# A change to a kernel

A Trainium2 kernel in raw Bass. Each change is traced through the code before it is run; then its result is given, and at the end why.

## The inputs

From the reference program:

~~~python
D_MODEL = 1024
BATCH = 1
SEQ = 512
DEPTH = 2
EPS_RMS = 1e-6
EPS_LN = 1e-5
W_CONV = D_MODEL
CONV_K = 31
W_POOL = D_MODEL
POOL_WINDOWS = (2, 4, 8, 16)
POOL_GROUPS = len(POOL_WINDOWS)
POOL_GW = W_POOL // POOL_GROUPS
W_EVEN_IN = 3 * W_CONV + 2 * W_POOL
W_EVEN_MIX = W_CONV + W_POOL
LRU_HEADS = 12
LRU_HD = 128
W_LRU = LRU_HEADS * LRU_HD
LRU_CONV_K = 4
LRU_C = 8.0
N_EVEN = (DEPTH + 1) // 2
N_ODD = DEPTH // 2
N_A_LAYERS = DEPTH // 2
N_B_LAYERS = DEPTH - N_A_LAYERS
SSM_GROUP = 16
SSM_GROUPS = D_MODEL // SSM_GROUP
SSM_STATE = 64
SSM_CHUNK = 128
DT_MIN = 1e-3
DT_MAX = 1e-1
HEAD_DIM = 64
N_HEADS = D_MODEL // HEAD_DIM
N_KV_HEADS = N_HEADS // 4
GQA_GROUP = N_HEADS // N_KV_HEADS
WINDOW = 128
ATTN_BLOCK = 128
ROPE_THETA = 500000.0
ROT_DIM = HEAD_DIM // 4
D_FF = 4 * D_MODEL
PLE_DIM = 256
RMS_EPS = 1e-6
NEG_INF = -1e30
_drawn_inputs = setup_inputs
def setup_inputs(seed=0):
    out = dict(first_inputs(seed))
    for name, value in second_inputs(seed + 1).items():
        if name != "x":
            out[name + "_2"] = value
    return out
def setup_inputs(seed=0):
    import zlib
    import numpy as np
    out = dict(_drawn_inputs(seed))
    spreads = {}
    factors = {'norm_even': 4.147,
     'conv_a_b': 8.0,
     'ln_a_g': 8.0,
     'ln_a_b': 8.0,
     'pool_b': 8.0,
     'norm_odd': 6.184,
     'b_rg': 8.0,
     'b_ig': 8.0,
     'norm_mix_2': 6.611,
     'ssm_lambda_re_2': 64.0,
     'ssm_log_dt_2': 2.714,
     'ssm_b_re_2': 3.684,
     'ssm_b_im_2': 3.704,
     'ssm_c_re_2': 3.753,
     'ssm_c_im_2': 3.718,
     'kv_norm_2': 8.0,
     'attn_sinks_2': 24.665,
     'norm_ple_2': 8.0,
     'norm_final_2': 7.99}
    for name, (base, spread) in spreads.items():
        noise = np.random.default_rng([zlib.crc32(name.encode()), seed]).standard_normal(out[name].shape)
        drawn = base * np.exp(spread * noise) if base else spread * noise
        out[name] = __import__('jax').numpy.asarray(drawn.astype(out[name].dtype))
    for name, factor in factors.items():
        out[name] = (out[name] * factor).astype(out[name].dtype)
    return out
~~~

## The kernel

This version passes the check below. Parts that the changes do not touch are left out, as marked.

~~~python
import itertools
import math
from collections import deque
from contextlib import ExitStack
import numpy as np
import concourse.bass as bass
from concourse import mybir
F32 = mybir.dt.float32
F32R = mybir.dt.float32r
ALU = mybir.AluOpType
ACT = mybir.ActivationFunctionType
AX = mybir.AxisListType
T = 512
PI = math.pi
TWO_PI_HI = 6.28125
TWO_PI_MID = float(np.float32(2 * PI - 6.28125))
TWO_PI_LO = float(np.float32(2 * PI - 6.28125 - TWO_PI_MID))
ROUND = 12582912.0
VECS = [
    ("norm_even", 8), ("conv_a_w", 31 * 8), ("conv_a_b", 8), ("ln_a_g", 8), ("ln_a_b", 8),
    ("pool_b", 8), ("pool_scale", 8), ("norm_odd", 8), ("conv_c_w", 4 * 12), ("conv_c_b", 12),
    ("b_rg", 12), ("b_ig", 12), ("lru_lambda", 12), ("final_norm", 8), ("norm_mix", 16),
    ("ssm_d", 8), ("kv_norm", 8), ("norm_mlp", 16), ("norm_ple", 16), ("norm_final", 8),
    ("sinks", 16),
]
VCOL = {}
_at = 0
for _n, _c in VECS:
# ... lines 29 to 36 stand in the diff
NSP = 96
EVEN = ("G0 A0 G1 A1 B0 B1 B2 B3 G2 A2 G3 A3 S0 S1 S2 S3 P0 B4 B5 G4 A4 G5 A5 B6 S4 B7 S5 S6 S7 "
        "G6 A6 G7 A7 P1 F0 F1 F2 F3 F4 F5 F6 F7 K0 K1 K2 K3 K4 K5 K6 K7 O0 O1 O2 O3 O4 O5 O6 O7").split()
ODD = ("X0 X1 X2 X3 X4 R0 X5 X6 X7 X8 X9 X10 X11 R1 G0 G1 G2 G3 G4 G5 R2 G6 G7 G8 G9 G10 G11 "
       "O0 O1 O2 O3 O4 O5 O6 O7 Q0 Q1 Q2 Q3").split()
EVEN = [(x[0], int(x[1:])) for x in EVEN]
ODD = [(x[0], int(x[1:])) for x in ODD]
EVEN_UNIT = {
    "G": lambda c: ("in_even", 0, 8 + c), "A": lambda c: ("in_even", 0, c), "B": lambda c: ("in_even", 0, 24 + c),
    "F": lambda c: ("in_even", 0, 16 + c), "S": lambda c: ("in_even", 0, 32 + c), "P": lambda h: ("pool", 0, h),
    "K": lambda n: ("out_even", 1, n), "O": lambda n: ("out_even", 0, n),
}
ODD_UNIT = {
    "X": lambda h: ("in_odd", 0, h), "R": lambda g: ("rgig", 0, g), "G": lambda h: ("in_odd", 0, 12 + h),
    "O": lambda n: ("out_odd", 0, n), "Q": lambda n: ("out_odd4", 0, n),
}
MLP = [("up", 0), ("up", 1), ("down", 0), ("up", 2), ("down", 1), ("up", 3), ("down", 2), ("down", 3)]
def mlp_units(l):
    return [(f"up{l}", 0, 8 * q + c) if p == "up" else (f"down{l}", q, c) for p, q in MLP for c in range(8)]
CONV_AT = [4, 14, 24, 34]
TAPS = 6
PARAMETERS = 12
PX_AT = {c: c for c in range(8)}
FILL = {0: (24, 0), **{n: (4, 8) for n in range(11, 17)}, 17: (0, 14)}
FILLED = {0: ("wq", 0, 4), 2: ("wq", 0, 5), 4: ("wq", 0, 6), 6: ("wq", 0, 7), 8: ("proj1", 0, 0), 10: ("proj1", 0, 1),
          12: ("woa", 0, 0), 14: ("woa", 0, 1), 16: ("woa", 0, 2)}
ROT_AT = {0: 3, 1: 4, 3: 5, 5: 6, 7: 7}
PJ_END = {6: (0,), 7: (1, 2), 8: (3, 4), 9: (5, 6), 10: (7,)}
def att_units():
    out = [("wk", 0, 0), ("wk", 0, 1), ("wv", 0, 0), ("wv", 0, 1)] + [("wq", 0, n) for n in range(8)]
# ... lines 67 to 71 left out
IDX = {what: i for i, what in enumerate(ORDER)}
# ... lines 73 to 84 left out
    def inc(self, name, key, by=1):
        s = self.sem(name)
        self.count[name] += by
        assert (name, key) not in self.value, (name, key)
        self.value[name, key] = self.count[name]
        return s, by
    def at(self, name, key):
        s = self.sem(name)
        assert self.known is None or (name, key) in self.known, (name, key)
        return s, self.known[name, key] if self.known else 1
class Banks:
    def __init__(self, aps):
        self.queue, self.bank = deque((ap, None) for ap in aps), {}
    def take(self, key, freed_by):
        ap, before = self.queue.popleft()
        self.queue.append((ap, freed_by if isinstance(freed_by, tuple) else (freed_by, key)))
        self.bank[key] = ap
        return ap, before
    def add(self, ap, before):
        self.queue.append((ap, before))
def program(nc, ctx, known, D):
    m = Signals(nc, ctx, known)
    inc, at = m.inc, m.at
# ... lines 108 to 110 left out
    RAW = sb("RAW", [128, NR, 1024])
    sb("pad0", [128, 16])
    WH = sb("WH", [128, NS, 1024], F32R)
    WL = sb("WL", [128, NS, 1024], F32R)
    VE = sb("VE", [128, NV])
    CO = sb("CO", [128, NCC])
    MEAN = sb("MEAN", [128, 128])
    NT = 9
    TMP = sb("TMP", [128, NT, 576])
    RS = sb("RS", [128, 2, T])
    SM = sb("SM", [128, 16])
    SP4 = sb("SP4", [128, 2, 12])
    SM2 = sb("SM2", [128, 25])
    G12 = sb("G12", [128, 8])
    MG = sb("MG", [128, 8, 2])
    sb("pad1", [128, 48])
    sub = ExitStack()
    COS, SIN = sb("COS", [128, 8, 4, 128], F32, sub), sb("SIN", [128, 8, 4, 128], F32, sub)
    sub.close()
    P0h, P0l = sb("P0h", [128, 8, T], F32R), sb("P0l", [128, 8, T], F32R)
    ACC = sb("ACC", [128, T])
    SPA = sb("SPA", [128, NSP])
    PW = sb("PW", [128, 2, 5, 32])
    SW = sb("SW", [128, 12, 32])
    FT = sb("FT", [128, 2, 32])
    psum = [ctx.enter_context(nc.psum_tensor(f"B{i}", [128, 512], F32)) for i in range(8)]
# ... lines 137 to 143 stand in the diff
    scope = ExitStack()
    sub = ExitStack()
    E1hf, E1lf, E2hf, E2lf = (sb(n, [128, 8, T], F32, sub) for n in ("E1hf", "E1lf", "E2hf", "E2lf"))
    sub.close()
    E1h, E1l = sb("E1h", [128, 8, T], F32R, scope), sb("E1l", [128, 8, T], F32R, scope)
    E2h, E2l = sb("E2h", [128, 8, T], F32R, scope), sb("E2l", [128, 8, T], F32R, scope)
    UP = sb("UP", [128, 8, 30 + T], F32, scope)
    LS = sb("LS", [128, T], F32, scope)
    AG = sb("AG", [128, 8, T], F32, scope)
    scope.close()
    ssm_tables = ExitStack()
    SPT = sb("SPT", [128, NSC], F32, ssm_tables)
    BB = sb("BB", [128, 2, 32, 16], F32, ssm_tables)
    sb("pad3", [128, 32], F32, ssm_tables)
    scope = ExitStack()
    Yh, Yl = sb("Yh", [128, 12, T], F32R, scope), sb("Yl", [128, 12, T], F32R, scope)
    XP = sb("XP", [128, 2, 3 + T], F32, scope)
    XC = [sb("XC", [128, 7, T], F32, scope)]
    GT = sb("GT", [128, 4, T], F32, scope)
    IX = sb("IX", [128, 8, T], F32, scope)
    scope.close()
    scope = ExitStack()
    CA = sb("CA", [128, 3, 2, 4, 5, 32], F32, scope)
    sb("gap0", [128, 256], F32, scope)
    U4 = sb("U4", [128, 4, 4, 128], F32, scope)
    BX = sb("BX", [128, 2, 32, 32], F32, scope)
# ... lines 170 to 183 left out
    RO = sb("RO", [128, 2, T], F32, scope)
# ... lines 185 to 192 left out
    RP = sb("RP", [128, 4, T], F32, sub)
# ... lines 194 to 237 left out
    def linear(pe, what, xh, xl, chunks, freed_by, ready=None, between={}, first=False):
        i = IDX[what]
        wh, wl = weights(i)
        b, before = banks.take(what, freed_by)
        if before:
            pe.wait_ge(*at(*before))
        pe.wait_ge(*at("w_hi" if first or not ready else "w_lo", i))
        chunks = list(chunks)
        ws = {c: slice(n * 128, n * 128 + 128) for n, c in enumerate(chunks)}
        def product(w, x, c, start=False, stop=False):
            return pe.matmul(b[:, :], w[:, ws[c]], x[:, c, :], start=start, stop=stop)
        for n, c in enumerate(chunks):
            if ready:
                pe.wait_ge(*at("x_hi", (ready, c)))
            product(wh, xh, c, start=n == 0)
            if first:
                pe.matmul(CB[0][:, 0:128], MEAN[:, :], MEAN[:, :], start=True, stop=True)
                if n:
                    pe.wait_ge(*at("x_lo", (ready, chunks[n - 1])))
                    product(wh, xl, chunks[n - 1])
            elif ready:
                product(wl, xh, c)
            else:
                product(wh, xl, c)
            if n in between:
                between[n]()
        if first:
            pe.wait_ge(*at("x_lo", (ready, chunks[-1])))
            product(wh, xl, chunks[-1])
        if first or not ready:
            pe.wait_ge(*at("w_lo", i))
        for c in chunks:
            if ready and not first:
                pe.wait_ge(*at("x_lo", (ready, c)))
                last = product(wh, xl, c, stop=c == chunks[-1])
            else:
                last = product(wl, xh, c, stop=c == chunks[-1])
        last.then_inc(*inc("unit", what))
# ... lines 276 to 299 left out
    def stat_sums(pe, k, fast=False, pool=banks):
        b, before = pool.take(("sums", k), "stat_ms")
# ... lines 302 to 307 left out
        for j in range(4):
            for i, x in enumerate(sums):
# ... lines 310 to 319 left out
    def stat_spread(pe, k, pool=banks):
        b, before = pool.take(("spread", k), "ln_n" if k == "ln" else "rs")
# ... lines 322 to 324 left out
        for j in range(4):
            last = pe.transpose(b[:, j * 128:j * 128 + 128], SM[:, 8 + j:9 + j].to_broadcast([128, 128]), ident)
        last.then_inc(*inc("stat_spread", k))
    NORMS = ["even", "ln", "odd", "final", "mix", "mlp0", "ple0", "att", "mlp1", "ple1", "out"]
    def rs(k):
        return RS[:, NORMS.index(k) % 2, :]
# ... lines 331 to 345 left out
    def add_to_h(dve, what, n, key, before=None):
# ... lines 347 to 352 left out
    def sp_start(sp):
# ... lines 354 to 360 left out
        sp.dma_start(CO[:, :], D["consts"]).then_inc(*inc("ld_consts", 0, 16))
# ... lines 362 to 365 left out
    def pe_even(pe):
# ... lines 367 to 369 left out
        for n, (kind, c) in enumerate(EVEN):
            what = even_what(n)
            if kind in "GABFS":
                linear(pe, what, P0h, P0l, range(8), "evac_d", "even" if n == 0 else None,
                       {2: {5: lambda: stat_sums(pe, "even", True)}, 3: {5: lambda: spread_even(pe)}}.get(n, {}), n == 0)
            elif kind == "P":
# ... lines 376 to 378 left out
                for g in range(2):
                    for j in range(2):
                        o = 4 * c + 2 * g + j
                        b, before = banks.take(("yb", o), "evac_d")
# ... lines 383 to 392 left out
            elif kind == "K":
                linear(pe, what, E1h, E1l, range(8), "h", "yb" if c == 0 else None,
                       {2: {4: lambda: ln_mean(pe)},
                        4: {1: lambda: stat_sums(pe, "ln", True), 7: lambda: stat_spread(pe, "ln")}}.get(c, {}))
            else:
                linear(pe, what, E2h, E2l, range(8), "h", "ya" if c == 0 else None)
    def ln_mean(pe):
        b, before = banks.take("mean", "ln_sub")
# ... lines 401 to 406 left out
    def act_even(act):
# ... lines 408 to 410 left out
        for c in range(8):
            act.wait_ge(*at(f"ld_h{c}", c))
            split_hi(act, "even", c, P0h[:, c, :], H[:, c, :], vec("norm_even", c))
# ... lines 414 to 428 left out
        for n in range(len(EVEN) + 3):
# ... lines 430 to 438 left out
            if n + 1 in CONV_AT:
                conv_first(act, CONV_AT.index(n + 1))
    def conv_first(act, p):
        for c in (2 * p, 2 * p + 1):
            act.wait_ge(*at("evac_d", ("in_even", 0, c)))
# ... lines 444 to 448 left out
    def act_even_follow(act, n, s):
        kind, c = EVEN[n]
        what = even_what(n)
        if kind == "G" and s == 0:
            act.wait_ge(*at("evac_d", what))
# ... lines 454 to 457 left out
        elif kind == "S" and s == 0:
            act.wait_ge(*at("evac_d", what))
            act.activation(E1hf[:, c, :], E1hf[:, c, :], ACT.Silu).then_inc(*inc("b_silu", c))
        elif kind == "P" and s == 1:
            for o in range(4 * c, 4 * c + 4):
                act.wait_ge(*at("evac_d", ("yb", o)))
                split_hi(act, "yb", o, E1h[:, o, :], E1lf[:, o, :], vec("pool_scale", o))
        elif kind == "F" and s == 0:
            act.wait_ge(*at("evac_d", what))
# ... lines 467 to 469 left out
        elif kind == "O" and s == 0:
            norm_in_act(act, "odd", c, [("odd", P0h, vec("norm_odd", c))], what)
# ... lines 472 to 477 left out
    def act_ln(act, n):
        for i in range(9):
# ... lines 480 to 488 left out
            if i in (1, 3, 6):
                highs(act, n + 4 + (1, 3, 6).index(i))
    def norm_in_act(act, k, c, outs, h_key, fast=False):
        act.wait_ge(*at("h", h_key))
        for key, dst, g in outs:
# ... lines 494 to 503 left out
    def dve_even(dve):
# ... lines 505 to 510 left out
        for c in range(8):
            split_lo_scaled(dve, "even", c, P0l[:, c, :], H[:, c, :], vec("norm_even", c), P0h[:, c, :])
# ... lines 513 to 534 left out
    def dve_even_follow(dve, n, s, parameters):
        kind, c = EVEN[n]
        what = even_what(n)
        if kind == "G" and s == 0:
            if c > 1:
                dve.wait_ge(*at("evac_d", ("in_even", 0, c - 2)))
            scaled(dve, tmp(2 + c % 2), what, "even").then_inc(*inc("evac_d", what))
        elif kind == "A" and s == 0:
            dve.wait_ge(*at("unit", what))
            dve.wait_ge(*at("glu_sig", c))
            dve.tensor_tensor(chunk(c), banks.bank[what][:, :], tmp(2 + c % 2), ALU.mult).then_inc(*inc("evac_d", what))
        elif kind == "B" and s == 0:
# ... lines 547 to 550 left out
            scaled(dve, TMP[:, 4 + c % 2, 16:16 + T], what, "even").then_inc(*inc("evac_d", what))
# ... lines 552 to 556 left out
        elif kind == "S" and s == 0:
            scaled(dve, E1hf[:, c, :], what, "even").then_inc(*inc("evac_d", what))
        elif kind == "P" and s == 0:
            for o in range(4 * c, 4 * c + 4):
                dve.wait_ge(*at("unit", what if o % 4 == 3 else ("yb", o)))
                dve.wait_ge(*at("b_silu", o))
                dve.scalar_tensor_tensor(E1lf[:, o, :], banks.bank["yb", o][:, :], vec("pool_b", o), E1hf[:, o, :],
                                         ALU.add, ALU.mult).then_inc(*inc("evac_d", ("yb", o)))
# ... lines 565 to 567 left out
        elif kind == "F" and s == 0:
            scaled(dve, AG[:, c, :], what, "even").then_inc(*inc("evac_d", what))
# ... lines 570 to 605 left out
        elif kind == "O" and s == 1:
            split_lo_scaled(dve, "odd", c, P0l[:, c, :], H[:, c, :], vec("norm_odd", c), P0h[:, c, :])
    def what_k(n):
        return ("out_even", 1, n)
    def pool_even(pool):
# ... lines 611 to 618 left out
        for n in range(len(EVEN) + 3):
# ... lines 620 to 630 left out
            if n in CONV_AT[1:]:
                conv_sums(pool, CONV_AT.index(n) - 1)
# ... lines 633 to 639 left out
    def pool_even_follow(pool, n, s):
# ... lines 641 to 649 left out
        elif kind == "B" and s == 0:
            g = c // 2
            src = 4 + c % 2
            pool.wait_ge(*at("evac_d", what))
# ... lines 654 to 667 left out
            pool.tensor_tensor(f, f, CO[:, CC["cnt"] + 16 * g:CC["cnt"] + 16 * g + 16], ALU.mult).then_inc(*inc("win", c))
# ... lines 669 to 677 left out
    rbanks.bank = banks.bank
    def pe_odd(pe):
        for _ in range(2):
            rbanks.queue.append(banks.queue.popleft())
        for n, (kind, c) in enumerate(ODD):
# ... lines 683 to 685 left out
            if kind in "XG":
                linear(pe, what, P0h, P0l, range(8), ("x_lo", ("xc" if kind == "X" else "y", c)), "odd" if n == 0 else None)
            elif kind == "O":
                if c == 0:
                    banks.queue.extend(rbanks.queue)
                linear(pe, what, Yh, Yl, range(8), "h", "y" if c == 0 else None)
            elif kind == "R":
                pe.wait_ge(*at("w_lo", i))
                for h in range(4 * c, 4 * c + 4):
                    pe.wait_ge(*at("x_lo", ("xc", h)))
                    for j, r in enumerate("ri"):
                        b, before = rbanks.take((r, h), "evac_a")
# ... lines 698 to 701 left out
            else:
# ... lines 703 to 708 left out
                for j in range(2):
                    b, before = banks.take(("q4", 2 * c + j), "h")
# ... lines 711 to 959 left out
    def act_params(act, part):
# ... lines 961 to 968 left out
        else:
            which = {2: 3, 3: 4}[part]
            act.wait_ge(*at("par", ("angle", which)))
            act.activation(sw(which), sw(5 + which), ACT.Sin).then_inc(*inc("par_a", ("sin", which)))
    def dve_params(dve):
# ... lines 974 to 988 left out
        def cmul(o, x, y, t):
            for i, (p, q) in enumerate(((0, 0), (1, 1), (0, 1), (1, 0))):
# ... lines 991 to 1031 left out
        dve.wait_ge(*at("par_a", ("sin", 4)))
# ... lines 1033 to 1066 left out
        tt(sw(4), sw(4), sw(0), ALU.mult, name="coef")
# ... lines 1068 to 1085 left out
    def dve_turns(dve, q):
        x, y, z = SIN[:, q, :, :], COS[:, q, :, :], four(CB[1][:, :])
        if q == 0:
# ... lines 1089 to 1091 left out
            dve.wait_ge(*at("iota", 0))
# ... lines 1093 to 1101 left out
    def act_iota(act):
        act.wait_ge(*at("scan", 10))
        act.activation(CB[0][:, 0:128], CO[:, CC["iota"]:CC["iota"] + 128], ACT.Copy).then_inc(*inc("iota", 0))
    def act_turns(act, q):
        x, y = SIN[:, q, :, :], COS[:, q, :, :]
        act.wait_ge(*at("turns", (q, 2)))
        act.activation(y, x, ACT.Abs).then_inc(*inc("cos", (q, 0)))
        act.wait_ge(*at("cos", (q, 0)))
        act.activation(y, y, ACT.Sin, bias=SM2[:, 24:25], scale=-2 * PI).then_inc(*inc("cos", (q, 1)))
        act.activation(x, x, ACT.Sin, scale=-2 * PI).then_inc(*inc("sin", q))
    def dve_direct(dve):
        di = SPT[0:32, SC["d4"]:SC["d4"] + 32].unsqueeze(2).to_broadcast([32, 32, 32])
        dve.wait_ge(*at("lru_r", 11))
        dve.tensor_tensor(DI, di, ident[0:32, 0:32].unsqueeze(1).to_broadcast([32, 32, 32]), ALU.mult).then_inc(
# ... lines 1116 to 1157 left out
    def in_products(pool, q):
        powers, other = table_parts("px", q)
        job_free(pool, "px", q)
        for i, (x, y) in enumerate(((0, 0), (1, 1), (0, 1), (1, 0))):
# ... lines 1162 to 1201 left out
    def pe_square_sums(pe, chunks):
        for c in chunks:
            if c == 0:
                _, before = banks.take(("sums", "final"), "stat_ms")
# ... lines 1206 to 1212 left out
    def pe_norms(pe):
        b, before = banks.take(("spread", "mix"), "ssm_mix")
        pe.wait_ge(*at(*before))
        pe.wait_ge(*at("stat_root", "final"))
        for j in range(4):
            last = pe.transpose(b[:, j * 128:j * 128 + 128], SM2[:, 20 + j:21 + j].to_broadcast([128, 128]), ident)
        last.then_inc(*inc("stat_spread", "mix"))
        b, before = banks.take(("spread", "final"), "rs")
        pe.wait_ge(*at(*before))
        for j in range(4):
            last = pe.transpose(b[:, j * 128:j * 128 + 128], SM2[:, 16 + j:17 + j].to_broadcast([128, 128]), ident)
# ... lines 1224 to 1304 left out
    def pe_transposes(pe, q):
        pe.wait_ge(*at("px", q))
        for r in range(2):
            b, before = banks.take(("mt", q, r), "mt")
            pe.wait_ge(*at(*before))
            for g in range(4):
                last = pe.transpose(b[:, g * 128:g * 128 + 128], PX[:, q, r, g, :], ident)
# ... lines 1312 to 1319 left out
    def pe_toeplitz(pe, q):
        z = q % 3
        b, before = banks.take(("tt", q), "tt_copy")
# ... lines 1323 to 1347 left out
    def pe_v(pe, q):
        for r in range(2):
            b, before = vbanks.take(("v", q, r), "state")
# ... lines 1351 to 1370 left out
    def dve_turn_in(dve, q):
# ... lines 1372 to 1377 left out
        dve.wait_ge(*at("sin", q))
# ... lines 1379 to 1414 left out
    def pe_y(pe, q):
        z = q % 3
        b, before = ybanks.take(("y", q), "gelu")
# ... lines 1418 to 1431 left out
    def act_g(act, q):
        act.wait_ge(*at(f"g_in{q % 2}", q))
        split_hi(act, "g", q, P0h[:, q, :], GB[:, 1, q % 2, :])
    def g_lo(eng, q):
        eng.wait_ge(*at("x_hi", ("g", q)))
        eng.tensor_tensor(P0l[:, q, :], GB[:, 1, q % 2, :], P0h[:, q, :].bitcast(F32), ALU.subtract).then_inc(
# ... lines 1438 to 1440 left out
    vbanks.bank = ybanks.bank = banks.bank
    def pe_ssm(pe):
# ... lines 1443 to 1448 left out
        b, before = banks.take("u0", "u4_d")
# ... lines 1450 to 1530 left out
    def pe_glu_start(pe, chunks):
        for what in GLU[:3]:
            i = IDX[what]
            wh, wl = weights(i)
            if chunks[0] == 0:
                _, before = banks.take(what, "evac_a" if what[2] > 7 else "evac_d")
# ... lines 1537 to 1539 left out
            for c in chunks:
                pe.wait_ge(*at("g_lo7" if c == 7 else "g_lo", ("g", c)))
                ws = slice(128 * c, 128 * c + 128)
                last = mm3(pe, b[:, :], wh[:, ws], wl[:, ws], P0h[:, c, :], P0l[:, c, :], c == 0, c == 7)
            if chunks[-1] == 7:
                last.then_inc(*inc("unit", what))
    def pe_glu(pe):
        pe_glu_start(pe, range(7, 8))
        for what in GLU[3:]:
            linear(pe, what, P0h, P0l, range(8), "evac_a" if what[2] > 7 else "evac_d")
# ... lines 1550 to 1561 left out
    def dve_glu(dve):
        for n in range(9):
            if n < 8:
# ... lines 1565 to 1573 left out
                dve.tensor_tensor(s, s, banks.bank[value][:, :], ALU.mult).then_inc(*inc("evac_d", value))
                dve.wait_ge(*at("evac_d", value))
# ... lines 1576 to 1599 left out
    def pe_proj(pe, l, h, pool=banks):
# ... lines 1601 to 1604 left out
        for n in range(4):
            c = 4 * h + n
            b, before = pool.take(("pj", l, c), "evac_a")
# ... lines 1608 to 1625 left out
    def mlp_split(l, q):
        if l == 0:
            return (P2h, P2l) if q % 2 else (P0h, P0l)
        return (R2h, R2l) if q % 2 else (P1h, P1l)
    def mlp_norm(l):
        return (P0h, P0l) if l else (P1h, P1l)
    def mlp_tmp(q, c):
        return tmp(2 + c % 4)
    def pe_mlp(pe, l):
        k = f"mlp{l}"
        for part, q in MLP:
            for c in range(8):
                what = (f"{part}{l}", 0, 8 * q + c) if part == "up" else (f"down{l}", q, c)
                if part == "up":
                    linear(pe, what, *mlp_norm(l), range(8), "evac_d", k if (q, c) == (0, 0) else None)
                else:
                    linear(pe, what, *mlp_split(l, q), range(8), "h", (f"hidden{l}", q) if c == 0 else None)
# ... lines 1643 to 1661 left out
    def act_hidden(act, l, q, c):
        s = mlp_tmp(q, c)
        act.wait_ge(*at("evac_d", (f"up{l}", 0, 8 * q + c)))
        act.activation(mlp_split(l, q)[0][:, c, :], s, ACT.Square)
        act.activation(s, s, ACT.Square).then_inc(*inc("x_hi", ((f"hidden{l}", q), c)))
    def dve_hidden(dve, l, q, c):
# ... lines 1668 to 1670 left out
        dve.scalar_tensor_tensor(mlp_tmp(q, c), banks.bank[what][:, :], 0.0, rs(f"mlp{l}"), ALU.max,
                                 ALU.mult).then_inc(*inc("evac_d", what))
# ... lines 1673 to 1705 left out
    def pe_ple(pe, l):
        for n in range(8):
            linear(pe, (f"gate{l}", 0, n), *mlp_norm(l), range(8), ("h", ("ple", l, n)), f"ple{l}" if n == 0 else None)
# ... lines 1709 to 1712 left out
    def ple_outs(n):
        return [("kv", P2h, vec("kv_norm", n)), ("att", P0h, vec("norm_mix", 8 + n))]
# ... lines 1715 to 1749 left out
    def act_last_halves(act):
        b = tmp(2)
        for t in range(2):
            act.wait_ge(*at("evac_d", ("last", t)))
# ... lines 1754 to 1763 left out
    def dve_last_halves(dve):
# ... lines 1765 to 1767 left out
        for t in range(2):
            dve.tensor_tensor(b[:, half(t)], x[:, half(t)], rs("ple1")[:, half(t)], ALU.mult).then_inc(*inc("evac_d", ("last", t)))
# ... lines 1770 to 1777 left out
    def act_ple_gate(act, l, n):
        act.wait_ge(*at("evac_d", (f"gate{l}", 0, n)))
# ... lines 1780 to 1790 left out
    def dve_q_in(dve, chunks):
        for c in chunks:
            split_lo_scaled(dve, "att", c, P0l[:, c, :], H[:, c, :], vec("norm_mix", 8 + c), P0h[:, c, :])
    def dve_ple(dve):
        stat_mean(dve, "ple0")
        for c in range(8):
            if c != 1:
                scaled(dve, ple_bank(0, c), ("gate0", 0, c), "ple0").then_inc(*inc("evac_d", ("gate0", 0, c)))
            if c == 0:
                scaled(dve, ple_bank(0, 1), ("gate0", 0, 1), "ple0").then_inc(*inc("evac_d", ("gate0", 0, 1)))
# ... lines 1801 to 1808 left out
    def dve_last_ple(dve):
        stat_mean(dve, "ple1")
        for c in range(8):
            if c == 7:
                dve_last_halves(dve)
                continue
            if c != 1:
                scaled(dve, ple_bank(1, c), ("gate1", 0, c), "ple1").then_inc(*inc("evac_d", ("gate1", 0, c)))
            if c == 0:
                scaled(dve, ple_bank(1, 1), ("gate1", 0, 1), "ple1").then_inc(*inc("evac_d", ("gate1", 0, 1)))
            dve_ple_sum(dve, 1, c)
    def pool_ple(pool, l):
        for n in range(9):
            if n < 8:
                lows(pool, IDX[(f"gate{l}", 0, n)] + 4)
                if n == 0:
                    stat_root(pool, f"ple{l}")
            if l == 0 and n < 8:
                add_square(pool, "att", n)
            elif l and n < 7:
                add_square(pool, "out", n)
    def rope_bufs(key):
        kind, n = key
        if kind == "k":
            return tmp(2 * n), tmp(2 * n + 1)
        return RP[:, 2 * (n % 2), :], RP[:, 2 * (n % 2) + 1, :]
    def rope_what(key):
        return ("wk" if key[0] == "k" else "wq", 0, key[1])
    def rope_out(key):
        return KT[:, key[1], :] if key[0] == "k" else Q[:, key[1], :]
    def dve_rope_in(dve, key):
# ... lines 1840 to 1867 stand in the diff
        wh, wl = weights(IDX[what])
        pe.wait_ge(*at("w_lo", IDX[what]))
        for tb in range(4):
            if hf == 0:
                _, before = banks.take(("v", tb), "evac_a")
                pe.wait_ge(*at(*before))
            o = banks.bank["v", tb][:, 0:256]
            for kc in range(4):
                c = 4 * hf + kc
                ts, ws = slice(128 * tb, 128 * tb + 128), slice(256 * kc, 256 * kc + 256)
                pe.matmul(o, P2h[:, c, ts], wh[:, ws], start=c == 0, stop=False)
                pe.matmul(o, P2h[:, c, ts], wl[:, ws], start=False, stop=False)
                last = pe.matmul(o, P2l[:, c, ts], wh[:, ws], start=False, stop=c == 7)
            if tb == 3:
                last.then_inc(*inc("unit", what))
            elif hf:
                last.then_inc(*inc("unit", ("v", tb)))
    def act_values(act):
        act.wait_ge(*at("v_root", 0))
        for tb in range(4):
            act.wait_ge(*at("unit", ("v", tb) if tb < 3 else ("wv", 0, 1)))
            act.activation(V[:, tb, :], banks.bank["v", tb][:, 0:256], ACT.Copy,
                           scale=RK[:, tb:tb + 1]).then_inc(*inc("evac_a", ("v", tb)))
    def place(n):
        a, hp, blk = n // 8, n // 4 % 2, n % 4
        return a, 4 * a + 2 * hp, blk, (128 if blk == 0 else 0), (128 if blk == 0 else 256)
    HALF = [slice(0, 64), slice(64, 128)]
    def pe_scores(pe, n):
# ... lines 1896 to 1898 left out
        for hf in range(2):
            b, before = banks.take(("s", n, hf), "att_s")
# ... lines 1901 to 1903 left out
        for j in range(2):
            for hf, p_ in enumerate(HALF):
# ... lines 1906 to 1916 left out
    def dve_scores(dve, n, hp):
# ... lines 1918 to 1923 left out
        mv = mask[:, k0:256].unsqueeze(1).to_broadcast([128, 2, nk])
# ... lines 1925 to 1960 left out
    def pe_weights(pe, n):
        for hf in halves(n):
            b, before = banks.take(("wt", n, hf), "evac_a")
            pe.wait_ge(*at(*before))
            for h in range(4):
# ... lines 1966 to 1968 left out
                last = pe.transpose(b[:, 128 * h:128 * h + 128], s_head(n, h)[:, o:o + 128], ident)
# ... lines 1970 to 1976 left out
    def pe_out(pe, n):
        a, c0, blk, k0, nk = place(n)
        b, before = banks.take(("o", n), "x_lo")
        pe.wait_ge(*at(*before))
        if n == 0:
            pe.wait_ge(*at("evac_a", ("v", 3)))
        for i, kh in enumerate(halves(n)):
            pe.wait_ge(*at("evac_a", ("wt", n, kh)))
            for hf, p_ in enumerate(HALF):
                kv = 2 * a + hf
                last = pe.matmul(b[p_, 0:256], V[:, blk - 1 + kh, 64 * kv:64 * kv + 64],
                                 wt_buf(n, kh)[:, 256 * hf:256 * hf + 256], start=i == 0, stop=i == len(halves(n)) - 1)
        last.then_inc(*inc("unit", ("o", n)))
    def out_parts(n):
        a, c0, blk, k0, nk = place(n)
        cs, ts = slice(c0, c0 + 2), slice(128 * blk, 128 * blk + 128)
        return P1h[:, cs, ts], P1l[:, cs, ts], banks.bank["o", n][:, 0:256].rearrange("p (c t) -> p c t", c=2)
    def act_out(act, n):
        hi, lo, bv = out_parts(n)
        act.wait_ge(*at("unit", ("o", n)))
        split_hi(act, "o", n, hi, bv)
    def dve_out(dve, n):
        hi, lo, bv = out_parts(n)
        split_lo(dve, "o", n, lo, bv, hi)
    def pe_att(pe):
        linear(pe, ("wk", 0, 0), P2h, P2l, range(8), "evac_d", "kv")
        stat_sums(pe, "att")
# ... lines 2004 to 2017 stand in the diff
        def fill(n, after):
            for _ in range(FILL.get(n, (4, 9))[after]):
                next(products)
        pe_scores(pe, 0)
        for n in range(18):
            if n < 15:
                pe_scores(pe, n + 1)
            if n > 1:
                pe_out(pe, n - 2)
            fill(n, 0)
# ... lines 2028 to 2035 stand in the diff
                pass
    fbanks = Banks([])
    fbanks.bank = banks.bank
    def pe_fill(pe):
        for n in (4, 5, 6, 7):
            yield from pe_queries(pe, n)
        for h in range(2):
            yield from pe_proj(pe, 1, h, fbanks)
        for j in range(4):
            yield from pe_wo(pe, "woa", j, fbanks)
    def pe_queries(pe, n):
        what = ("wq", 0, n)
        wh, wl = weights(IDX[what])
        b, before = fbanks.take(what, "evac_d")
        pe.wait_ge(*at(*before))
        pe.wait_ge(*at("w_hi", IDX[what]))
        for c in range(8):
            ws = slice(128 * c, 128 * c + 128)
            pe.matmul(b[:, :], wh[:, ws], P0h[:, c, :], start=c == 0, stop=False)
            yield
            pe.matmul(b[:, :], wh[:, ws], P0l[:, c, :], start=False, stop=False)
            yield
        pe.wait_ge(*at("w_lo", IDX[what]))
        for c in range(8):
            last = pe.matmul(b[:, :], wl[:, 128 * c:128 * c + 128], P0h[:, c, :], start=False, stop=c == 7)
            if c == 7:
# ... lines 2062 to 2067 left out
    def pe_wo(pe, part, j, pool):
# ... lines 2069 to 2074 left out
        for m in range(2):
            n = 2 * j + m
            b, before = pool.take((part, n), ("h", wo_sum(part, n)))
# ... lines 2078 to 2093 left out
    def act_att(act):
        highs(act, IDX[("wk", 0, 0)] + 4)
        highs(act, IDX[("wk", 0, 1)] + 4)
        stat_copy(act, "att")
        highs(act, IDX[("wv", 0, 1)] + 4)
        act_values(act)
        highs(act, IDX[("wq", 0, 3)] + 4)
        for n in range(18):
            act_proj(act, 1, PJ_END.get(n - 1, ()))
            if n - 1 in FILLED:
                highs(act, IDX[FILLED[n - 1]] + 4)
            if n < 16:
                act_exp(act, n)
            if 1 < n:
                act_out(act, n - 2)
            if 0 < n < 17:
                act_weights(act, n - 1)
            if n == 3:
                act_p(act, 1)
        highs(act, IDX[("woa", 0, 3)] + 4)
        for n in range(8):
            norm_in_act(act, "mlp1", n, [("mlp1", P0h, vec("norm_mlp", 8 + n))], ("wo", 0, n))
            if n % 2 == 0:
                highs(act, IDX[("wob", 0, n // 2)] + 4)
    def dve_att(dve):
        dve_q_in(dve, (3, 4))
        stat_mean(dve, "att")
        dve_q_in(dve, (5, 6))
        dve.wait_ge(*at("stat_root", "att"))
        dve.tensor_copy(RK[:, :], SM[:, 8:12]).then_inc(*inc("v_root", 0))
        dve_q_in(dve, [7])
# ... lines 2125 to 2138 stand in the diff
            if n < 16:
                dve_scores(dve, n, 0)
                dve_scores(dve, n, 1)
# ... lines 2142 to 2148 stand in the diff
            if 0 < n < 17:
                dve_sum(dve, n - 1)
            if n < 16:
                dve_maxima(dve, n)
            if n in ROT_AT and n:
                dve_rope_in(dve, ("q", ROT_AT[n]))
            if n == 4:
                dve_p(dve, 1)
        dve_out(dve, 15)
        dve_wo(dve, "woa", 6)
        dve_wo(dve, "woa", 7)
        for n in range(9):
            if n < 8:
                dve_wo(dve, "wob", n)
            if n > 0:
                split_lo_scaled(dve, "mlp1", n - 1, P0l[:, n - 1, :], H[:, n - 1, :], vec("norm_mlp", 7 + n),
                                P0h[:, n - 1, :])
    def pool_att(pool):
# ... lines 2167 to 2183 stand in the diff
        for n in range(8):
            add_square(pool, "mlp1", n)
            if n in (0, 2, 4, 7):
                lows(pool, IDX[("wob", 0, n // 2)] + 4)
    OUT = {}
    def out_bank(j, half):
        return OUT["out", j, half]
    def pe_turn(pe, c, j):
        pe.wait_ge(*(at("weighted", (7, j // 2)) if c == 7 else at("weighted", c)))
        if ("out", j, c // 4) not in OUT:
            OUT["out", j, c // 4], before = banks.take(("out", j, c // 4), "out")
            pe.wait_ge(*at(*before))
        x = 128 * (c % 4)
        last = pe.transpose(out_bank(j, c // 4)[:, x:x + 128], PJ[:, c, 128 * j:128 * j + 128], ident)
        if c % 4 == 3:
            last.then_inc(*inc("turned", (j, c // 4)))
    def pe_end(pe):
        assert len(banks.queue) == 8
        for t in range(2):
            _, before = banks.take(("sums", ("out", t)), "stat_ms")
            pe.wait_ge(*at(*before))
        def sums(x, t, last=False):
            b = banks.bank["sums", ("out", t)]
            for j in range(2):
                p = pe.matmul(b[:, j:j + 1], x[:, 256 * t + j * 128:256 * t + j * 128 + 128], MEAN[:, 0:1],
                              start=not last and j == 0, stop=last and j == 1)
# ... lines 2210 to 2291 left out
        pool_ssm(pool)
        pool_glu(pool)
        lows(pool, IDX[("proj0", 0, 1)] + 4)
        pool_mlp(pool, 0)
        pool_ple(pool, 0)
        pool_att(pool)
        pool_mlp(pool, 1)
        pool_ple(pool, 1)
        pool_end(pool)
    def sync(sp):
        sp_start(sp)
        for i in range(NR, len(ORDER)):
            if i not in range(GLU0 + 3, GLU0 + 6):
                fetch(sp, i)
            if i == IDX[("out_even", 1, 7)] + 6:
                sp.wait_ge(*at("unit", ("out_even", 1, 7)))
                sp.dma_start(SPT[:, :], D["ssm"]).then_inc(*inc("ld_ssm", 0, 16))
            elif i in (IDX[("out_odd", 0, 0)] + 5, IDX[("out_odd", 0, 0)] + 6):
                for d in range(2):
                    sp_px_zero(sp, 2 * (i - IDX[("out_odd", 0, 0)] - 5) + d)
            elif i == GLU0 + 1:
                sp_zeros(sp)
            elif i == GLU0 + 2:
                sp_ssm(sp)
            elif i == GLU0 + 5:
                sp.wait_ge(*at("ca", 7))
                for kc in range(2):
# ... lines 2319 to 2325 stand in the diff
        for j in range(4):
            sp.wait_ge(*at("out_a", j))
            sp.wait_ge(*at("out_d", j))
            sp.dma_start(D["out"][j], Q[:, 2 * j:2 * j + 2, :]).then_inc(*inc("st_out", j, 16))
        sp.wait_ge(*at("st_out", 3))
    with nc.Block() as block:
        block.tensor(tensor)
        block.scalar(scalar)
        block.vector(vector)
        block.gpsimd(gpsimd)
        block.sync(sync)
    return m.value
def matrices(x):
    heads = [(0, 4), (1, 5), (2, 6), (3, 7), (8, 12), (9, 13), (10, 14), (11, 15)]
    cols = np.concatenate([np.arange(64) + 64 * h for pair in heads for h in pair])
    rg = np.concatenate([x["w_rg"][0], x["w_ig"][0]])
    return {
        "in_even": x["w_in_even"][0], "out_even": x["w_out_even"][0], "pool": x["pool_w"][0],
        "in_odd": x["w_in_odd"][0], "out_odd": x["w_out_odd"][0], "rgig": rg,
        "glu": x["ssm_w_glu_2"][0], "up0": x["w_up_2"][0], "down0": x["w_down_2"][0],
        "up1": x["w_up_2"][1], "down1": x["w_down_2"][1], "gate0": x["w_ple_gate_2"][0],
        "gate1": x["w_ple_gate_2"][1], "proj0": x["w_ple_proj_2"][0], "proj1": x["w_ple_proj_2"][1],
        "wk": x["w_k_2"], "wv": x["w_v_2"], "wq": x["w_q_2"][0][:, cols], "wo": x["w_o_2"][0][cols, :],
    }
def unit_tiles(what):
    name, a, b = what
    if name == "pool":
# ... lines 2353 to 2364 left out
def pack(order, mats):
    out = np.empty((len(order), 128, 8, 128), np.float32)
    for i, what in enumerate(order):
# ... lines 2368 to 2377 left out
                out[i, :, 2 * h + 1, :] = m[12 + 4 * b + h]
        else:
            for j, (r, c) in enumerate(unit_tiles(what)):
                out[i, :, j, :] = m[r * 128:r * 128 + 128, c * 128:c * 128 + 128]
    return out.reshape(len(order), 128, 1024)
def vectors(x):
    cols = []
    def add(v, n):
        cols.append(np.asarray(v).reshape(n, 128).T)
    add(x["norm_even"][0], 8)
    cols.append(x["conv_a_w"][0].reshape(31, 8, 128).transpose(2, 1, 0).reshape(128, 248))
    for n in ("conv_a_b", "ln_a_g", "ln_a_b", "pool_b", "pool_scale", "norm_odd"):
        add(x[n][0], 8)
    cols.append(x["conv_c_w"][0].reshape(4, 12, 128).transpose(2, 1, 0).reshape(128, 48))
    for n in ("conv_c_b", "b_rg", "b_ig", "lru_lambda"):
        add(x[n][0], 12)
    add(x["final_norm"], 8)
    add(x["norm_mix_2"], 16)
    add(x["ssm_d_2"][0], 8)
    add(x["kv_norm_2"], 8)
    add(x["norm_mlp_2"], 16)
    add(x["norm_ple_2"], 16)
    add(x["norm_final_2"], 8)
    heads = [8 * a + 4 * hf + 2 * hp + j for a in range(2) for hp in range(2) for hf in range(2) for j in range(2)]
    cols.append(np.repeat(x["attn_sinks_2"][0][heads][None, :], 128, axis=0))
    return np.ascontiguousarray(np.concatenate(cols, axis=1))
# ... lines 2404 to 2413 stand in the diff
    c[:, CC["mask"]:CC["mask"] + 256] = np.where(ok, 0.0, -1e30)
    for g in range(4):
        w = 2 << g
        c[:, CC["cnt"] + 16 * g:CC["cnt"] + 16 * g + 16] = w / np.minimum(np.arange(1, 17), w)
    c[:, CC["iota"]:CC["iota"] + 128] = np.arange(128)
    return c
def rope_tables():
    inv = np.float32(500000.0) ** (-np.arange(0, 16, 2, dtype=np.float32) / np.float32(16))
    ang = np.arange(T, dtype=np.float32)[None, :] * inv[:, None].astype(np.float32)
    r = np.zeros((128, 2, T), np.float32)
# ... lines 2424 to 2430 stand in the diff
        return a.reshape(32, 2, 64).transpose(1, 2, 0).reshape(128, 32)
    ldt = np.repeat(x["ssm_log_dt_2"][0][:, None], 64, axis=1)
    b = [x[n][0].reshape(32, 2, 64, 16).transpose(1, 2, 0, 3).reshape(128, 512) for n in ("ssm_b_re_2", "ssm_b_im_2")]
    c = [x[n][0].reshape(32, 2, 16, 64).transpose(1, 3, 0, 2).reshape(128, 512) for n in ("ssm_c_re_2", "ssm_c_im_2")]
    small = [gn(x["ssm_lambda_re_2"][0]), gn(x["ssm_lambda_im_2"][0]), gn(ldt)]
    large = b + c + [np.tile(x["ssm_d_2"][0].reshape(32, 32).T, (4, 1))]
    return [np.ascontiguousarray(np.concatenate(p, axis=1)) for p in (small, large)]
def build(nc, known, arrays):
    D = {n: nc.dram_tensor(f"in_{n}", a, F32, kind="ExternalInput").ap() for n, a in arrays.items()}
    for n in "ug":
        D[n] = nc.dram_tensor(n, (8, 128, 4, 128), F32, kind="Internal").ap()
    D["out"] = nc.dram_tensor("out_0", (4, 128, 2, T), F32, kind="ExternalOutput").ap()
    with ExitStack() as ctx:
        return program(nc, ctx, known, D)
def layout(x):
    t = lambda a: np.ascontiguousarray(a)
    small, large = ssm_parameters(x)
    return {
        "w": pack(ORDER, matrices(x)),
        "xT": t(x["x"][0].T.reshape(8, 128, T)),
        "pT": t(x["p_2"][:, 0].transpose(0, 2, 1).reshape(2, 2, 128, T).transpose(0, 2, 1, 3)),
        "vecs": vectors(x),
        "consts": constants(),
        "rope": rope_tables(),
        "ssm": large, "ssm_small": small, "zeros": np.zeros((128, 3840), np.float32),
    }
SHAPES = {"w": (len(ORDER), 128, 1024), "xT": (8, 128, T), "pT": (2, 128, 2, T), "vecs": (128, NV), "consts": (128, NCC),
          "rope": (128, 2, T), "ssm": (128, NSC), "ssm_small": (128, NSP),
          "zeros": (128, 3840)}
def kernel(**inputs):
# ... lines 2461 to 2463 left out
    arrays = layout({n: np.asarray(a) for n, a in inputs.items()})
# ... lines 2465 to 2468 left out
~~~

## The check

Each version is built for the chip and then run in the instruction-level simulator with its race detector on. The run must end, and the outputs must be finite and agree with the reference within bounds. A version can fail by a data race, a semaphore race, a deadlock, NaN or inf, wrong values, a read of memory that it has not written, or a refusal by the build. The simulator fills memory that was never written with NaN and refuses most reads of bytes that still belong to an earlier tile. The race detector takes semaphore waits and drains, with what follows from them, as order. Queue order serves between TensorE's matmuls and transposes, except in the row-tile case below; on another engine it does not order a compute instruction's write after an earlier compute instruction's read, whatever the distance. It also counts as data races, when nothing orders them, two engines on one PSUM bank and 32-partition quadrant, reads included; two matmuls from different row tiles of one tiling mode into one bank and quadrant; and two Pool instructions in which different Q7 cores both read or both write the same 16 partitions, the cores being counted from each operand's start partition. A wait on an engine's compute instruction covers its earlier compute instructions. Most reads of SBUF or PSUM bytes last written under another tensor's name are refused, padding included.

## Change 1, to the kernel above

~~~diff
--- before.py
+++ after.py
@@ -29,8 +29,8 @@
     VCOL[_n] = _at
     _at += _c
 NV = _at
-CC = {"ident": 0, "rot": 128, "mask": 256, "cnt": 512, "iota": 576}
-NCC = 704
+CC = {"ident": 0, "mask": 128, "cnt": 384, "iota": 448}
+NCC = 576
 SC = {"br": 0, "bi": 512, "cr": 1024, "ci": 1536, "d4": 2048}
 NSC = 2080
 SP = {"lre": 0, "lim": 32, "ldt": 64}
@@ -137,7 +137,6 @@
     banks = Banks(psum[:6])
     CB = psum[6:]
     ident = CO[:, 0:128]
-    rot = CO[:, CC["rot"]:CC["rot"] + 128]
     mask = CO[:, CC["mask"]:CC["mask"] + 256]
     sink = VE[:, VCOL["sinks"]:VCOL["sinks"] + 16]
     sb("pad2", [128, 32])
@@ -1840,28 +1839,25 @@
         what = rope_what(key)
         if key[0] == "q" and key[1] < 2:
             dve.wait_ge(*at("unit", ("wv", 0, 1)))
+            dve.memset(rope_bufs(key)[1], 0.0)
         elif key[0] == "q":
             dve.wait_ge(*at("rope", ("q", key[1] - 2)))
         scaled(dve, rope_bufs(key)[0], what, "att").then_inc(*inc("evac_d", what))
-    def pe_rope(pe, key):
-        b, before = banks.take(("rot", key), "rope_m")
-        pe.wait_ge(*at(*before))
-        pe.wait_ge(*at("evac_d", rope_what(key)))
-        pe.matmul(b[:, :], rot, rope_bufs(key)[0], start=True, stop=True).then_inc(*inc("unit", ("rot", key)))
-    def dve_rope_sin(dve, key):
-        dve.wait_ge(*at("unit", ("rot", key)))
-        dve.wait_ge(*at("ld_rope", 0))
-        dve.tensor_tensor(rope_bufs(key)[1], banks.bank["rot", key][:, :], RO[:, 1, :], ALU.mult).then_inc(
-            *inc("rope_m", ("rot", key)))
-    def pool_rope_cos(pool, key):
-        pool.wait_ge(*at("unit", ("rot", key)))
-        pool.wait_ge(*at("ld_rope", 0))
-        s = rope_bufs(key)[0]
-        pool.tensor_tensor(s, s, RO[:, 0, :], ALU.mult).then_inc(*inc("rope_y", key))
+    ROPES = [("k", 0), ("k", 1)] + [("q", n) for n in range(8)]
+    def sp_rope(sp, key):
+        s, t = rope_bufs(key)
+        sp.wait_ge(*at("ld_rope", (ROPES[ROPES.index(key) - 1], 3) if key != ROPES[0] else 0))
+        sp.wait_ge(*at("evac_d", rope_what(key)))
+        for n, (to, of) in enumerate(((0, 8), (8, 0), (64, 72), (72, 64))):
+            sp.dma_start(t[to:to + 8, :], s[of:of + 8, :]).then_inc(*inc("ld_rope", (key, n), 16))
+    def pool_rope(pool, key):
+        s, t = rope_bufs(key)
+        pool.wait_ge(*at("ld_rope", (key, 3)))
+        pool.tensor_tensor(s, s, RO[:, 0, :], ALU.mult).then_inc(*inc("rope_y", (key, "cos")))
+        pool.tensor_tensor(t, t, RO[:, 1, :], ALU.mult).then_inc(*inc("rope_y", (key, "sin")))
     def dve_rope_out(dve, key):
         s, t = rope_bufs(key)
-        dve.wait_ge(*at("rope_y", key))
-        dve.wait_ge(*at("rope_m", ("rot", key)))
+        dve.wait_ge(*at("rope_y", (key, "sin")))
         dve.tensor_tensor(rope_out(key), s, t, ALU.add).then_inc(*inc("rope", key))
     def pe_values(pe, hf):
         what = ("wv", 0, hf)
@@ -2004,14 +2000,9 @@
         linear(pe, ("wk", 0, 1), P2h, P2l, range(8), "evac_d")
         stat_spread(pe, "att")
         pe_values(pe, 0)
-        pe_rope(pe, ("k", 0))
-        pe_rope(pe, ("k", 1))
         pe_values(pe, 1)
-        for n in range(3):
+        for n in range(4):
             linear(pe, ("wq", 0, n), P0h, P0l, range(8), "evac_d")
-            if n:
-                pe_rope(pe, ("q", n - 1))
-        linear(pe, ("wq", 0, 3), P0h, P0l, range(8), "evac_d", between={3: lambda: pe_rope(pe, ("q", 2))})
         for _ in range(2):
             fbanks.queue.append(banks.queue.popleft())
         products = pe_fill(pe)
@@ -2028,8 +2019,6 @@
             if 0 < n < 17:
                 pe_weights(pe, n - 1)
             fill(n, 1)
-            if n in ROT_AT:
-                pe_rope(pe, ("q", ROT_AT[n]))
         banks.queue.extend(fbanks.queue)
         for j in range(4):
             for _ in pe_wo(pe, "wob", j, banks):
@@ -2125,14 +2114,11 @@
         dve_rope_in(dve, ("k", 0))
         dve_rope_in(dve, ("k", 1))
         for n in range(2):
-            dve_rope_sin(dve, ("k", n))
-        for n in range(2):
             dve_rope_out(dve, ("k", n))
         for n in range(4):
             if n < 3:
                 dve_rope_in(dve, ("q", n))
             if n > 0:
-                dve_rope_sin(dve, ("q", n - 1))
                 dve_rope_out(dve, ("q", n - 1))
         dve_rope_in(dve, ("q", 3))
         for n in range(18):
@@ -2142,7 +2128,6 @@
             if n > 2:
                 dve_out(dve, n - 3)
             if n - 2 in ROT_AT:
-                dve_rope_sin(dve, ("q", ROT_AT[n - 2]))
                 dve_rope_out(dve, ("q", ROT_AT[n - 2]))
             if n > 11:
                 dve_wo(dve, "woa", n - 12)
@@ -2167,17 +2152,17 @@
         lows(pool, IDX[("wk", 0, 0)] + 4)
         stat_root(pool, "att")
         lows(pool, IDX[("wv", 0, 0)] + 4)
-        pool_rope_cos(pool, ("k", 0))
-        pool_rope_cos(pool, ("k", 1))
+        pool_rope(pool, ("k", 0))
+        pool_rope(pool, ("k", 1))
         for n in range(4):
             if n:
-                pool_rope_cos(pool, ("q", n - 1))
+                pool_rope(pool, ("q", n - 1))
             lows(pool, IDX[("wq", 0, n)] + 4)
         for n in range(18):
-            if n and n - 1 in ROT_AT:
-                pool_rope_cos(pool, ("q", ROT_AT[n - 1]))
             if 0 < n < 17:
                 pool_weights(pool, n - 1)
+            if n and n - 1 in ROT_AT:
+                pool_rope(pool, ("q", ROT_AT[n - 1]))
             if n - 1 in FILLED:
                 lows(pool, IDX[FILLED[n - 1]] + 4)
         lows(pool, IDX[("woa", 0, 3)] + 4)
@@ -2319,7 +2304,13 @@
                     sp.dma_start(p_buf(0, kc), D["pT"][0][:, kc, :]).then_inc(*inc(f"ld_p{kc}", 0, 16))
                 sp.wait_ge(*at("unit", ("glu", 0, 8)))
                 sp.dma_start(RO[:, :, :], D["rope"]).then_inc(*inc("ld_rope", 0, 16))
-            elif i == IDX[("wq", 0, 1)] + 2:
+            if i == IDX[("wk", 0, 1)] + 6:
+                sp_rope(sp, ("k", 0))
+                sp_rope(sp, ("k", 1))
+            for n in range(8):
+                if i == IDX[("wq", 0, n)] + 6:
+                    sp_rope(sp, ("q", n))
+            if i == IDX[("wq", 0, 1)] + 2:
                 sp.wait_ge(*at("unit", ("wv", 0, 1)))
                 for kc in range(2):
                     sp.dma_start(p_buf(1, kc), D["pT"][1][:, kc, :]).then_inc(*inc(f"ld_p{kc}", 1, 16))
@@ -2404,10 +2395,6 @@
 def constants():
     c = np.zeros((128, NCC), np.float32)
     c[:, 0:128] = np.eye(128, dtype=np.float32)
-    for base in (0, 64):
-        for d in range(8):
-            c[base + d + 8, CC["rot"] + base + d] = -1.0
-            c[base + d, CC["rot"] + base + d + 8] = 1.0
     i = np.arange(128)[:, None]
     j = np.arange(256)[None, :]
     ok = (j <= i + 128) & (i + 128 - j < 128)
@@ -2424,7 +2411,7 @@
     r[:, 0, :] = 1.0
     for base in (0, 8, 64, 72):
         r[base:base + 8, 0, :] = np.cos(ang)
-        r[base:base + 8, 1, :] = np.sin(ang)
+        r[base:base + 8, 1, :] = np.sin(ang) if base % 64 else -np.sin(ang)
     return r
 def ssm_parameters(x):
     def gn(a):
~~~

### Trace

1. Hunks in order.
 - `CC`/`NCC`: `rot` is dropped and `CO` shrinks from 704 to 576 columns.
 - The `rot` view is removed.
 - Rope helpers: a DVE memset of `RP[:,1]` and `RP[:,3]`; `pe_rope`, `dve_rope_sin` and `pool_rope_cos` go; `sp_rope` (four DMAs, `ld_rope`) and `pool_rope` (two ops, `rope_y`) arrive.
 - `pe_att`: ten bank takes are removed.
 - `dve_att`: the sin calls are removed.
 - `pool_att`: the new calls, with weights before rope in the loop.
 - `sync`: rope copies are placed at fetch indices.
 - `constants`: the rot entries are removed.
 - `rope_tables`: the sign moves into the sine.

2. Layout. ident 0..127, mask 128..383, cnt 384..447 (four times 16), iota 448..575, total 576. These abut exactly. The host fills mask, cnt and iota through `CC`, and `SHAPES` uses `NCC`. Later tensors slide down by 512 bytes, and the overlays slide together. No printed line still names `rot`.

3. Arithmetic. The old product gave `out[base+d] = -s[base+d+8]` and `out[base+d+8] = s[base+d]`. The new copies give t[0:8]=s[8:16], t[8:16]=s[0:8], t[64:72]=s[72:80], t[72:80]=s[64:72]. For `base % 64`: bases 0 and 64 give 0, so minus; 8 and 72 give 8, so plus. The signs match. `RO[:,1]` is zero on the other 96 partitions, so those rows of t must only be finite.

4. Do those rows hold written data? For q0 and q1, `dve.memset(rope_bufs(key)[1], 0.0)` fills RP[:,1] and RP[:,3]. Later q keys reuse t, whose unrotated rows stay 0·0. For k0 and k1, t is `tmp(1)` and `tmp(3)`, with no memset. `tmp(3)` was written over its width by `mlp_tmp(q, c)` = tmp(2 + c%4) in MLP 0, finite, under the name TMP. For `tmp(1)` the writers are in lines left out; TMP is a permanent tensor, so no other name owns its bytes. Finite stale values times 0 vanish. This stays the one unproved read.

5. Are stale writers ordered before the Pool read and the DMA write? `sp.wait_ge(*at("evac_d", rope_what(key)))` waits on a DVE instruction that scales with `rs("att")`, which follows the att sums, Pool's root and ACT's copy. ACT's squares on tmp(3) were handed back through `x_hi`, whose consumers precede these sums. The chain covers what is visible.

6. The q buffers. `dve_rope_in` for q0 waits `unit ("wv",0,1)`, then memsets, then scales with `evac_d`. SP's wait on that covers the memset, so the DMA write follows it. For q2, DVE waits `rope (q,0)`, the reader of the same s and t, then scales; SP waits for that. q3 to q7 repeat this. Pool overwrites s only after `ld_rope (key, 3)`, by which time all four DMAs have finished reading s.

7. Semaphore. RO gives 16; k0 gives 80, k1 144, q0 208, up to q7 at 656. Could the four DMAs in flight confuse a wait? The Trainium skill's DMA page warns that DMAs in flight sharing a semaphore can meet an intermediate count. Waits are only on the full total, and `sp.wait_ge(... (previous key, 3))` holds back the next group until that total. Only one set of increments can meet 80. The first key waits for 16. This closes exactly.

8. Pool. `pool.tensor_tensor(t, t, RO[:, 1, :])` has SBUF operands, all starting at partition 0, so each core keeps its own lanes. DVE waits for `(key, "sin")`; a wait on it covers the earlier cos instruction. RO was loaded before the first copy.

9. DMA operands: eight partitions of SBUF, contiguous 512 fp32 rows, partition in dim 0, source and destination in different slots. Legal on the SP queue.

10. Removed waits. `unit ("rot", key)` held DVE's KT write until after `pe_values(0)`. Now KT follows `unit ("wk",0,1)` through `evac_d`. If KT overlaid P2 chunks 0 to 3, its write would need another order after `pe_values(0)`. The old code wrote KT without waiting for `pe_values(1)`, so KT cannot overlay P2 chunks 4 to 7; its placement is left out. For Q, rope_in of q1 precedes rope_out of q0, so wq1 is complete as before. `ld_rope` on DVE is subsumed by Pool.

11. SP can now block; is there a cycle? Let b be the index of wk0; wq n is b+4+n. The k copies run after fetch b+7. The Pool has finished lows through b+5, so the slot of b+7-NR is free for NR of at least 2. q0 copies run after fetch b+10; Pool has done `lows` through b+7 before `pool_rope(q0)`, so NR of at least 3 is needed. q1: fetch b+11 against lows through b+8. q2: b+12 against b+9. q3: b+13 against b+10. q4 at Pool n=2: b+14 against b+11 from FILLED[0]. q5 at n=4, q6 at n=6, q7 at n=8 keep the distance of 3. NR is not printed, but +6 against +4, an end that `lows` stops short of, fits 3 or more. ACT's highs reach b+6 and b+10 before its loop, then keep FILLED's pace.

12. While SP blocks on `evac_d wq5` after fetch b+15 (DVE n=3), PE needs wq5 (b+9) and wq6 (b+10), fetched already. For q7, SP sits at b+17 until DVE n=7 while PE is on proj1, b+12 and b+13. Index b+7 is also `IDX[wq,1]+2`: the k copies come first, then the wait for wv1; neither feeds the other backward.

13. Fill pace, 24 steps per query if the left-out yields match. wq4 is done after n=0. wq5 needs 48, and there are 50 after n=2. wq6 needs 72, with 76 after n=4. wq7 needs 96, with 102 after n=6. So each rope_in in ROT_AT finds its unit.

14. Banks. Eight rotate: wk0, sums, wk1, spread, v0, v1, v2, v3, then wq0 on wk0's bank, wq1 on the sums bank, wq2 on wk1's, wq3 on spread's. The two moved to `fbanks` are v0's and v1's, freed by `evac_a`. Scores(0) wait evac_a of v2 and v3; scores(1) wait evac_d wq0 and wq1; scores(2) wait wq2 and wq3.

15. Six-bank loop. At n=2, the second wt(1) waits for `att_s` of score 2, so DVE must finish n=1 and then score 2, which stands ahead of rope_out q3. Neither needs wt(1). Would score buffers need wt(1) first? The old code had the same relation at n=10, where no rot take stands: wt(9) waits for scores(10). So the buffers allow it. At n=3, the first half of wt(2) waits for `x_lo` of o0, done by `dve_out` ahead of rope_out q4. No cycle found.

16. Last uses. q7: rope_in at DVE n=7, Pool at n=8, rope_out at DVE n=9, before scores(12) at PE n=11. `pe_end` still finds eight banks.

17. Weighing. No certain fault was found. The riskiest access is Pool's read of the uncopied rows of `tmp(1)`; ordering is given by SP's wait on `evac_d`, and harmlessness by the zero rows of `RO[:,1,:]`, provided the slot was written before. Next comes the SP blocking, closed by the distance of three if NR is 3 or more, then KT's earlier write. The forecast is a pass.

Verdict before the run: it passes the check (chance of passing: 77 in 100).

### Result

The version passed the check.

## Why change 1 passed

A near version read memory that it had not written, or went out of bounds:

~~~text
RuntimeError: Attempt to read data for sbuf tensor RP (id: 74) accessed memory that's potentially conflicting with
  - P2l (line 109, 
~~~

From that version to this one:

~~~diff
--- before.py
+++ after.py
@@ -31,5 +31,5 @@
 NV = _at
 CC = {"ident": 0, "mask": 128, "cnt": 384, "iota": 448}
-NCC = 704
+NCC = 576
 SC = {"br": 0, "bi": 512, "cr": 1024, "ci": 1536, "d4": 2048}
 NSC = 2080
@@ -1840,4 +1840,5 @@
         if key[0] == "q" and key[1] < 2:
             dve.wait_ge(*at("unit", ("wv", 0, 1)))
+            dve.memset(rope_bufs(key)[1], 0.0)
         elif key[0] == "q":
             dve.wait_ge(*at("rope", ("q", key[1] - 2)))
~~~

The added copies fill only partitions 0 to 15 and 64 to 79 of `t`, while `pool.tensor_tensor(t, t, RO[:, 1, :], ALU.mult)` reads all 128. For q keys, `t` is `RP[:, 1]` or `RP[:, 3]`. The near version lacked the memset, and its run refused a read of `RP` whose bytes potentially conflict with `P2l`. So at least part of `RP` lies where `P2l` was. The check's rule that a read of bytes last written under another tensor's name is refused decides the case. Likely the refused read is Pool's first sine product; the message prints no instruction. The other differing line, `NCC`, changes the width of `CO` and of the `consts` input, and so moves the tensors allocated after `CO` together; it writes nothing in `RP`.

`dve.memset(rope_bufs(key)[1], 0.0)` for q0 and q1 writes both slots over all partitions under the name `RP`. It stands after the wait on `unit ("wv", 0, 1)`, whose matmuls are the values' last reads of `P2l`. It also stands before the `evac_d` increment that SP waits on, so the copies cannot be overwritten by it. Later q keys wait for `rope` two keys back and reuse initialised rows, where zero times the zero sine stays zero. For k keys, `t` is a slot of `TMP`, which is allocated outside the closed scopes. The old rotation matmul filled a whole bank, so its product wrote all of `t`.

On a chip. No chip run of this version is shown, and a pass in the simulator leaves that open.

The trace in hindsight. Steps 4 and 6 decided it: the memset fills both `RP` slots, after the `wv` wait and before the SP copies. They did not connect `RP` with `P2l`, and step 17 ranked `tmp(1)` above the slots that the near run shows to be the sharp place. The pass settles for the checker that `tmp(1)` held acceptable data, that the earlier `KT` write races with nothing, and that SP's new waits close no cycle. Those three rested on left-out lines: the writers of `tmp(1)`, the placement of `KT`, and `NR`. The 24 fill steps per query in step 13 rested on left-out yields too. Recounted, `ld_rope` ends at 16 + 10 · 64 = 656, and the fill totals 24, 50, 76 and 102 hold.

To carry over. When a full-width write is replaced by copies into a few partitions, check every partition the next read covers. In an overlaid buffer, find the line that first writes the rest under the new name, after the old tensor's last reader and before the copies.
